# A change to a kernel

A Trainium2 kernel in raw Bass. Each change is traced through the code before it is run; then its result is given, and at the end why.

## The inputs

From the reference program:

~~~python
D_MODEL = 1024
BATCH = 1
SEQ = 256
DEPTH = 1
N_MIXERS = 4
CHUNK = 64
CONV_K = 5
PLE_DIM = 256
GDN_QK_HEADS = 8
GDN_V_HEADS = 16
GDN_HEAD_DIM = 128
GDN_KEY_WIDTH = GDN_QK_HEADS * GDN_HEAD_DIM
GDN_VAL_WIDTH = GDN_V_HEADS * GDN_HEAD_DIM
GDN_CONV_CH = 2 * GDN_KEY_WIDTH + GDN_VAL_WIDTH
GDN_IN = GDN_CONV_CH + GDN_VAL_WIDTH + 4 * GDN_V_HEADS
M2_D_INNER = 2 * D_MODEL
M2_HEAD_DIM = 64
M2_HEADS = M2_D_INNER // M2_HEAD_DIM
M2_GROUPS = 4
M2_HEADS_PER_GROUP = M2_HEADS // M2_GROUPS
M2_STATE = 128
M2_CONV_CH = M2_D_INNER + 2 * M2_GROUPS * M2_STATE
M2_IN = M2_D_INNER + M2_CONV_CH + 2 * M2_HEADS
HG_EXPAND = 128
HG_HEADS = D_MODEL // HG_EXPAND
HG_WIDTH = HG_HEADS * HG_EXPAND
HG_IN = 5 * HG_WIDTH
GLA_HEADS = 4
GLA_KEY_WIDTH = D_MODEL // 2
GLA_VAL_WIDTH = D_MODEL
GLA_K = GLA_KEY_WIDTH // GLA_HEADS
GLA_V = GLA_VAL_WIDTH // GLA_HEADS
GLA_GATE_RANK = 16
GLA_GATE_TEMP = 16.0
GLA_IN = 2 * GLA_KEY_WIDTH + 2 * GLA_VAL_WIDTH + 2 * GLA_GATE_RANK
def setup_inputs(seed=0):
    out = dict(first_inputs(seed))
    for name, value in second_inputs(seed + 1).items():
        if name != "x":
            out[name + "_2"] = value
    return out
def setup_inputs(seed=0):
    import zlib
    import numpy as np
    out = dict(_drawn_inputs(seed))
    spreads = {}
    factors = {'gdn_norm_w': 2.805,
     'moe_b_group': 8.0,
     'moe_b_router': 4.663,
     'e_norm_2': 2.729,
     'e_g_head_2': 4.725,
     'e_s_pool_2': 5.519,
     'o_norm_2': 3.845,
     'o_g_kv_2': 8.0,
     'o_g_q_2': 8.0,
     'o_g_k_2': 8.0}
    for name, (base, spread) in spreads.items():
        noise = np.random.default_rng([zlib.crc32(name.encode()), seed]).standard_normal(out[name].shape)
        drawn = base * np.exp(spread * noise) if base else spread * noise
        out[name] = jnp.asarray(drawn.astype(out[name].dtype))
    for name, factor in factors.items():
        out[name] = (out[name] * factor).astype(out[name].dtype)
    return out
~~~

## The kernel

This version passes the check below. Parts that the changes do not touch are left out, as marked.

~~~python
from contextlib import contextmanager
import numpy as np
import concourse.bass as bass
from concourse import mybir
F32 = mybir.dt.float32
ALU = mybir.AluOpType
ACT = mybir.ActivationFunctionType
AX = mybir.AxisListType.X
P = 128
T = 256
NT = T // P
D = 1024
KT = D // P
UC = 256
QKH, VH, HD = 8, 16, 128
REP = VH // QKH
TAPS = 5
EXPERTS, TOPK, HID, GROUPS = 32, 2, 256, 4
EPG = EXPERTS // GROUPS
AH, AD = 4, 256
POOL_WINDOWS = (2, 4, 8, 16)
CH, CD = 16, 64
IH, IDIM = 4, 64
SEL = 64
BUCKETS, MAXDIST = 32, 128
ALPHA = 2.0 ** 0.25
BIG = 1e30
LEVELS = (1, 2, 4, 8, 16, 32, 64)
NSLOT = 6
TAKEN = -2.0 ** 126
ARENA = 27500
U_GDN = 0
U_GOUT = U_GDN + 3 * QKH
U_MOE = U_GOUT + 8
U_PE = U_MOE + 3 * EXPERTS
U_POOL = U_PE + 5
U_EIN = U_POOL + 1
U_EOUT = U_EIN + 28
U_OIN = U_EOUT + 8
U_UK = U_OIN + 10
U_OOUT = U_UK + 2
UNITS = U_OOUT + 4
F_ENORM, F_ONORM, F_HEAD, F_POOL, F_KV, F_Q, F_K = 0, 8, 16, 24, 32, 34, 35
FEATS = 36
class Point:
    def __init__(self, line, value, loop):
        self.line, self.value, self.loop = line, value, loop
    def before(self):
        return Point(self.line, self.value - self.loop.per[self.line.name], self.loop)
    def at(self):
        if self.loop is None:
            return self.value
        per = self.loop.per.get(self.line.name, 0)
        if self.loop.open:
            return self.loop.i * per + self.value if per else self.value
        return self.value + (self.loop.n - 1) * per
class Loop:
    def __init__(self, n, i, per):
        self.n, self.i, self.per, self.open = n, i, per, True
class Line:
    def __init__(self, prog, name, step=1):
        self.prog, self.name, self.step, self.count = prog, name, step, 0
        self.sem = prog.nc.alloc_semaphore(name)
        prog.lines.append(self)
    def mark(self, ins):
        ins.then_inc(self.sem, self.step)
        self.count += self.step
        return Point(self, self.count, self.prog.loop)
    def now(self):
        return Point(self, self.count, self.prog.loop)
class Prog:
    def __init__(self, nc, per):
        self.nc, self.per, self.loop, self.lines, self.found, self.seen = nc, per, None, [], {}, {}
        self.pe, self.act, self.dve, self.pool = (Line(self, n) for n in ("pe", "act", "dve", "pool"))
    def need(self, engine, *points):
        for p in points:
            if p is None:
                continue
            key = (engine.engine, p.line.name, id(p.loop))
            if self.seen.get(key, -1) >= p.value:
                continue
            self.seen[key] = p.value
            engine.wait_ge(p.line.sem, p.at())
    def barrier(self):
        for e in (self.nc.tensor, self.nc.scalar, self.nc.vector, self.nc.gpsimd):
            self.need(e, *(l.now() for l in (self.pe, self.act, self.dve, self.pool)))
    @contextmanager
    def fori(self, name, n):
        starts = self.starts = {l.name: l.count for l in self.lines}
        per = self.per.get(name, {})
        with self.nc.Fori(0, n, 1) as i:
            self.loop = Loop(n, i, per)
            self.seen = {}
            yield i
            self.loop.open = False
        self.found[name] = {l.name: l.count - starts[l.name] for l in self.lines}
        for l in self.lines:
            l.count = starts[l.name] + n * (l.count - starts[l.name])
        self.loop = None
        self.seen = {}
def constants():
    r = np.arange(P)
    i, j = r[:, None], r[None, :]
    eye = (i == j).astype(np.float32)
    upto = [i <= j, i >= j]
    behind = [i > j, i < j]
    keep = [i >= j, i <= j]
    def level(b):
        return (i // (2 * b) == j // (2 * b)) & ((i // b) % 2 == 1) & ((j // b) % 2 == 0)
    def four(fwd, bwd):
        return np.stack([fwd, fwd, bwd, bwd], 1).astype(np.float32)
    t = np.arange(T)
    late = np.stack([t[None, :] > P * n + r[:, None] for n in range(NT)], 1)
    window = []
    for w in POOL_WINDOWS:
        back = t[None, :] - t[:, None]
        window.append(((back >= 0) & (back < w)) / np.minimum(t + 1, w)[None, :] - (back == 0))
    window = np.stack(window).reshape(len(POOL_WINDOWS), NT, P, T).transpose(2, 0, 1, 3)
    dist = np.maximum(np.arange(2 * T) - (T - 1), 0)
    half = BUCKETS // 2
    far = half + (np.log(np.maximum(dist, 1).astype(np.float32) / np.float32(half))
                  / np.float32(np.log(MAXDIST / half)) * np.float32(BUCKETS - half)).astype(np.int32)
    bucket = np.where(dist < half, dist, np.minimum(far, BUCKETS - 1))
    onehot = np.zeros((P, 2 * T))
    onehot[bucket, np.arange(2 * T)] = 1
    common = {
        "ident": eye, "ones": np.ones((P, P)), "upto_all": i <= j,
        "columns": np.tile(np.array([1e-6, 1e-5, 0.5 * -np.log(HD), 1.0, -1.0, 0, 0, 0]), (P, 1)),
        "rank4": np.tile(np.arange(4, 0, -1), (P, NT)), "rank8": np.tile(np.arange(8, 0, -1), (P, NT)),
    }
    delta = {
        "upto": np.stack(upto, 1), "behind": np.stack(behind, 1),
        "bars": four(~keep[0], ~keep[1]) * BIG,
        "levels_t": np.stack([four(level(b).T, level(b)) for b in LEVELS], 1),
        "level1": four(level(1), level(1).T),
        "ident4": four(eye, eye),
    }
    late = {"late": late * BIG, "onehot": onehot}
    flat = lambda g: {k: np.ascontiguousarray(v.reshape(P, -1).astype(np.float32)) for k, v in g.items()}
    return {"common": flat(common), "delta": flat(delta), "late": flat(late), "pool": flat({"window": window})}
def const_map(group):
    at, out = 0, {}
    for k, v in constants()[group].items():
        out[k] = (at, v.shape[1])
        at += v.shape[1]
    return out, at
class Build:
    def __init__(self, nc, ins, out, per, upto=99, dbg=None):
        self.nc, self.ins, self.out, self.dbg = nc, ins, out, dbg
        self.p = p = Prog(nc, per)
        self.pe, self.act, self.dve, self.pool = p.pe, p.act, p.dve, p.pool
        self.need = p.need
        for engine, line in ((nc.tensor, p.pe), (nc.scalar, p.act), (nc.vector, p.dve), (nc.gpsimd, p.pool)):
            engine.sem_inc(line.sem, 1024)
            line.count = 1024
        self.ps = nc.alloc_psum_tensor("ps", [P, 8, 512], F32)
        self.slots = nc.alloc_sbuf_tensor("slots", [P, NSLOT, KT, UC], F32)
        self.arrived = [Line(p, f"slot{s}_arrived", 16) for s in range(NSLOT)]
        self.last = {}
        self.small = Line(p, "small_arrived", 16)
        self.scratch_done = Line(p, "bias_rows_stored", 16)
        self.stored = Line(p, "output_stored", 16)
        self.bias_rows = nc.dram_tensor("bias_rows", (CH, 2 * T), F32, kind="Internal").ap()
        self.x = nc.alloc_sbuf_tensor("x", [P, NT, D], F32)
        self.xt = nc.alloc_sbuf_tensor("xt", [P, KT, T], F32)
        self.yt = nc.alloc_sbuf_tensor("yt", [P, 16, T], F32)
        cm, n = const_map("common")
        self.cst = nc.alloc_sbuf_tensor("cst", [P, n], F32)
        self.c = {k: self.cst[:, a:a + m] for k, (a, m) in cm.items()}
        self.arena = nc.alloc_sbuf_tensor("arena", [P, ARENA], F32)
        self.top = 0
        self.stages(upto)
    def alloc(self, name, shape):
        n = int(np.prod(shape[1:]))
        v = self.arena[:shape[0], self.top:self.top + n]
        self.top += n
        assert self.top <= ARENA, (name, self.top)
        if len(shape) > 2:
            names = "abcd"[:len(shape) - 1]
            v = v.rearrange(f"p ({' '.join(names)}) -> p {' '.join(names)}",
                            **{k: m for k, m in zip(names, shape[1:])})
        return v
    def fresh(self):
        self.p.barrier()
        self.top = 0
    def consts(self, group, at=None):
        cm, n = const_map(group)
        v = self.alloc(group, [P, n]) if at is None else at[:, 0:n]
        self.load(v, self.ins["c_" + group])
        self.c.update({k: v[:, a:a + m] for k, (a, m) in cm.items()})
    def load(self, dst, src, queue=None):
        return self.small.mark((queue or self.nc.scalar).dma_start(dst, src))
    def bank(self, b, n=512, at=0):
        return self.ps[:, b, at:at + n]
    def refill(self, slot, unit, point):
        self.need(self.nc.sync, point)
        return self.arrived[slot].mark(self.nc.sync.dma_start(self.slots[:, slot], self.ins["wu"][unit]))
    def stages(self, upto):
        I = self.ins
        self.load(self.cst[:, :], I["c_common"])
        self.load(self.xt[:, :, :], I["xt"])
        for s in range(3):
            self.refill(s, U_GDN + s, None)
        self.refill(3, U_GOUT + 3, None)
        self.load(self.x[:, :, :], I["x"].rearrange("a (n p) d -> p (a n) d", p=P))
        self.gdn()
# ... lines 207 to 220 left out
    def gdn(self):
        nc, I, p, need, c = self.nc, self.ins, self.p, self.need, self.c
        pe, act, dve, pool = self.pe, self.act, self.dve, self.pool
        A, V, G, M = nc.scalar, nc.vector, nc.gpsimd, nc.tensor
        al = self.alloc
# ... lines 226 to 228 left out
        dtb = al("dtb", [P, 32])
        cw = al("cw", [P, QKH, 4 * TAPS])
        nw = al("gdn_nw", [P, 1])
        self.load(wab[:, :, :], I["wab"])
# ... lines 233 to 235 left out
        ready = self.load(nw[:, :], I["gdn_norm_w"].rearrange("a (p b) -> (a p) b", b=1))
# ... lines 237 to 243 left out
        GC, BE, BG, GS = range(4)
        gate = al("gate", [P, 4, 2 * NT, VH])
# ... lines 246 to 273 left out
        up = c["upto"].rearrange("p (d i) -> p d i", d=2)
# ... lines 275 to 291 left out
        NI = 4
# ... lines 293 to 301 left out
        sc = al("sc", [P, 4, 2 * NT, REP])
        gb, dm, am, an = (al(n, mats) for n in ("gb", "dm", "am", "an"))
        at, att, mt, X, XT = (al(n, mats) for n in ("at", "att", "mt", "X", "XT"))
        vn = al("vn", mats)
        er, qd, kdec, S = (al(n, [P, NI, P]) for n in ("er", "qd", "kdec", "S"))
# ... lines 307 to 314 left out
        ident = c["ident"]
# ... lines 316 to 318 left out
        class Next:
            raw_done = {}
            def __init__(nx, h, note):
                nx.h, nx.note, nx.ops, nx.copied = h, note, [], []
                nx.behind = note
# ... lines 324 to 340 left out
            def taps(nx):
                nx.t1 = dve.mark(V.tensor_copy(
                    cwh[:, :], cw[:, bass.ds(nx.h, 1), :].rearrange("p a b -> p (a b)")
                    if not isinstance(nx.h, int) else cw[:, nx.h, :]))
                need(V, nx.t1)
            def conv(nx, tap, pair):
                if tap == 0:
                    need(V, nx.copied[2 * pair], nx.copied[2 * pair + 1])
                for s in (2 * pair, 2 * pair + 1):
                    src, w = raw[:, s, tap:tap + T], cwh[:, s * TAPS + tap:s * TAPS + tap + 1]
                    if tap == 0:
                        q = dve.mark(V.tensor_scalar(cn[:, s], src, w, None, ALU.mult))
                    else:
                        need(V, nx.last[s])
                        q = dve.mark(V.scalar_tensor_tensor(cn[:, s], src, w, cn[:, s], ALU.mult, ALU.add))
                    nx.last[s] = q
# ... lines 357 to 380 left out
        def head(i, nx):
# ... lines 382 to 384 left out
            G_ = (lambda j: nx.group(j)) if nx else (lambda j: None)
# ... lines 386 to 617 left out
    def col(self, k):
        return self.c["columns"][:, k:k + 1]
    def project(self, name, first, units, halves, lhs, evac, skip=0):
        M, pe = self.nc.tensor, self.pe
        groups = 4 // halves
# ... lines 623 to 643 left out
        with self.p.fori(name, n) as i:
# ... lines 645 to 647 left out
            for cg in range(groups):
                self.note(name, f"bank{cg}", free[cg])
    def norm_rows(self, src, sq, width, eps, st, center=False):
        A, V, act, dve = self.nc.scalar, self.nc.vector, self.act, self.dve
        for t in range(NT):
            if center:
# ... lines 654 to 656 left out
                self.need(V, q)
                q = dve.mark(V.tensor_scalar(src[:, t], src[:, t], st[:, 2 + t:3 + t], None, ALU.subtract))
                self.need(A, q)
            q = act.mark(A.activation(sq[:, t], src[:, t], ACT.Square, accum_out=st[:, t:t + 1]))
        self.need(A, q)
        q = act.mark(A.activation(st[:, 0:NT], st[:, 0:NT], ACT.Ln, scale=1.0 / width, bias=self.col(eps)))
        self.need(A, q)
        return act.mark(A.activation(st[:, 0:NT], st[:, 0:NT], ACT.Exp, scale=-0.5))
    def turn(self, src, dst, ktiles, ready, banks, scale=None):
        M, A = self.nc.tensor, self.nc.scalar
        free = [None] * len(banks)
        self.need(M, *ready)
        for g in range(ktiles // 2):
            b = g % len(banks)
            self.need(M, free[b])
            for k in range(2):
                for t in range(NT):
                    q = M.transpose(self.bank(banks[b], P, (2 * k + t) * P),
                                    src[:, t, (2 * g + k) * P:(2 * g + k + 1) * P], self.c["ident"])
            q = self.pe.mark(q)
            self.need(A, q)
            if scale is None:
                free[b] = self.act.mark(A.activation(
                    dst[:, 2 * g:2 * g + 2, :], self.bank(banks[b]).rearrange("p (k t) -> p k t", k=2), ACT.Copy))
            else:
                for k in range(2):
                    free[b] = self.act.mark(A.activation(
                        dst[:, 2 * g + k, :], self.bank(banks[b], T, k * T), ACT.Copy, scale=scale(2 * g + k)))
        return free[b]
    def layer_norm(self, row, st, sq, gb):
        V, dve = self.nc.vector, self.dve
        q = self.norm_rows(self.x, sq, D, 1, st, center=True)
        self.need(V, q, gb[1])
        for t in range(NT):
            q = dve.mark(V.scalar_tensor_tensor(self.x[:, t], self.x[:, t], st[:, t:t + 1], gb[0][:, row],
                                                ALU.mult, ALU.mult))
            self.need(V, q)
            q = dve.mark(V.tensor_tensor(self.x[:, t], self.x[:, t], gb[0][:, 2 + row], ALU.add))
        return q
    def moe(self):
        nc, I, p, need, c = self.nc, self.ins, self.p, self.need, self.c
        pe, act, dve, pool = self.pe, self.act, self.dve, self.pool
        A, V, M = nc.scalar, nc.vector, nc.tensor
        self.fresh()
        al = self.alloc
        rows = al("rows", [P, 4, D])
        wr = al("w_route", [P, KT, GROUPS + EXPERTS])
        br = al("b_route", [P, GROUPS + EXPERTS])
        st = al("st", [P, 4])
        sq = al("sq", [P, NT, D])
        self.load(wr[:, :, :], I["w_route"])
        self.load(br[:, :], I["b_route"].to_broadcast([P, GROUPS + EXPERTS]))
        self.load(rows[:, 0:2], I["ln_g"][0].unsqueeze(0).to_broadcast([P, 2, D]))
        loaded = self.load(rows[:, 2:4], I["ln_b"][0].unsqueeze(0).to_broadcast([P, 2, D]))
        for s in (4, 5):
            self.refill(s, U_MOE + s, None)
        def add(cg, b, q):
            need(V, q)
            cols = bass.ds(cg * UC, UC)
            return dve.mark(V.scalar_tensor_tensor(
                self.x[:, :, cols], self.x[:, :, cols], ALPHA, self.bank(b).rearrange("p (t n) -> p t n", t=NT),
                ALU.mult, ALU.add))
        self.project("delta_out", U_GOUT, 8, 2, self.yt, add)
        need(V, dve.now())
        q = self.layer_norm(0, st, sq, (rows, loaded))
        q = self.turn(self.x, self.xt, KT, [q], [0, 1])
        NG = GROUPS + EXPERTS
        lg = al("lg", [P, NT, NG])
        comb = al("comb", [P, NT, GROUPS, EPG])
        m = al("m", [P, NT, 8])
        g1 = al("g1", [P, NT, GROUPS])
        e1, e2, o1, o2 = (al(n, [P, NT, EPG]) for n in ("e1", "e2", "o1", "o2"))
        need(M, q, loaded)
        for t in range(NT):
            for k in range(KT):
                q = M.matmul(self.bank(2, NG, t * NG), self.xt[:, k, t * P:(t + 1) * P], wr[:, k, :],
                             start=(k == 0), stop=(k == KT - 1), skip_group_check=True)
        q = pe.mark(q)
        need(V, q)
        def v(ins):
            need(V, dve.mark(ins))
        def first_of(o, x, mx, rank, n):
            v(V.tensor_tensor(o, x, mx.to_broadcast([P, NT, n]), ALU.is_equal))
            v(V.tensor_tensor(o, o, rank, ALU.mult))
            v(V.tensor_reduce(m[:, :, 7], o, AX, ALU.max))
            v(V.tensor_tensor(o, o, m[:, :, 7].unsqueeze(2).to_broadcast([P, NT, n]), ALU.is_equal))
        r4 = c["rank4"].rearrange("p (t n) -> p t n", t=NT)
        r8 = c["rank8"].rearrange("p (t n) -> p t n", t=NT)
        gl = lg[:, :, 0:GROUPS]
        v(V.tensor_tensor(lg[:, :, :], self.bank(2, NT * NG).rearrange("p (t n) -> p t n", t=NT),
                          br[:, :].unsqueeze(1).to_broadcast([P, NT, NG]), ALU.add))
        v(V.tensor_reduce(m[:, :, 0], gl, AX, ALU.max))
        v(V.tensor_tensor(e1[:, :, 0:GROUPS], gl, m[:, :, 0].unsqueeze(2).to_broadcast([P, NT, GROUPS]), ALU.subtract))
        q = dve.now()
        need(A, q)
        ex = act.mark(A.activation(e1[:, :, 0:GROUPS], e1[:, :, 0:GROUPS], ACT.Exp))
        first_of(g1[:, :, :], gl, m[:, :, 0].unsqueeze(2), r4, GROUPS)
        need(V, ex)
        v(V.tensor_reduce(m[:, :, 1], e1[:, :, 0:GROUPS], AX, ALU.add))
        v(V.reciprocal(m[:, :, 1], m[:, :, 1]))
        v(V.memset(e1[:, :, :], 0.0))
        el = lg[:, :, GROUPS:].rearrange("p t (g e) -> p t g e", g=GROUPS)
        for g in range(GROUPS):
            v(V.tensor_tensor(e2[:, :, :], el[:, :, g], g1[:, :, g:g + 1].to_broadcast([P, NT, EPG]), ALU.mult))
            v(V.tensor_tensor(e1[:, :, :], e1[:, :, :], e2[:, :, :], ALU.add))
        v(V.tensor_reduce(m[:, :, 2], e1[:, :, :], AX, ALU.max))
        first_of(o1[:, :, :], e1[:, :, :], m[:, :, 2].unsqueeze(2), r8, EPG)
        v(V.scalar_tensor_tensor(e2[:, :, :], o1[:, :, :], -BIG, e1[:, :, :], ALU.mult, ALU.add))
        v(V.tensor_reduce(m[:, :, 3], e2[:, :, :], AX, ALU.max))
        first_of(o2[:, :, :], e2[:, :, :], m[:, :, 3].unsqueeze(2), r8, EPG)
        v(V.tensor_tensor(m[:, :, 4], m[:, :, 3], m[:, :, 2], ALU.subtract))
        need(A, dve.now())
        ex = act.mark(A.activation(m[:, :, 4], m[:, :, 4], ACT.Exp))
        need(V, ex)
        v(V.tensor_scalar(m[:, :, 5], m[:, :, 4], 1.0, None, ALU.add))
        v(V.reciprocal(m[:, :, 5], m[:, :, 5]))
        v(V.tensor_tensor(m[:, :, 5], m[:, :, 5], m[:, :, 1], ALU.mult))
        v(V.tensor_tensor(m[:, :, 6], m[:, :, 5], m[:, :, 4], ALU.mult))
        v(V.tensor_tensor(o1[:, :, :], o1[:, :, :], m[:, :, 5].unsqueeze(2).to_broadcast([P, NT, EPG]), ALU.mult))
        v(V.tensor_tensor(o2[:, :, :], o2[:, :, :], m[:, :, 6].unsqueeze(2).to_broadcast([P, NT, EPG]), ALU.mult))
        v(V.tensor_tensor(o1[:, :, :], o1[:, :, :], o2[:, :, :], ALU.add))
        for g in range(GROUPS):
            v(V.tensor_tensor(comb[:, :, g], o1[:, :, :], g1[:, :, g:g + 1].to_broadcast([P, NT, EPG]), ALU.mult))
        FT = HID // P
        sg = al("sg", [P, 2, NT, HID])
        hh = al("hh", [P, 2, NT, HID])
        ht = al("ht", [P, 2, FT, T])
        cs = al("cs", [P, NT, 2])
        zero = al("zero", [P, P])
        v(V.memset(zero[:, :], 0.0))
        v(V.memset(ht[:, :, :, :], 0.0))
        down = lambda s: self.slots[:, s].rearrange("p a b -> p (a b)").rearrange("p (f n) -> p f n", f=FT)
        need(M, dve.now(), act.now())
        for b in range(4):
            q = M.matmul(self.bank(4 + b), zero[:, :], self.x[:, b // 2, (b % 2) * 512:(b % 2 + 1) * 512],
                         start=True, stop=False, skip_group_check=True)
        def down_product(e, s):
            need(M, self.arrived[s].now())
            for b in range(4):
                for f in range(FT):
                    q = M.matmul(self.bank(4 + b), ht[:, e, f, (b // 2) * P:(b // 2 + 1) * P],
                                 down(s)[:, f, (b % 2) * 512:(b % 2 + 1) * 512], start=False, stop=True,
                                 skip_group_check=True)
            return pe.mark(q)
        combv = comb[:, :, :, :].rearrange("p t g e -> p t (g e)")
        with p.fori("experts", EXPERTS // 2) as i:
            need(V, self.behind("experts", "gate_read1"))
            sc = dve.mark(V.tensor_copy(cs[:, :, :], combv[:, :, bass.ds(i * 2, 2)]))
            need(V, sc)
            for e in range(2):
                gate, up = 3 * e, 3 * e + 1
                need(M, self.arrived[gate].now(), self.arrived[up].now())
                if e == 0:
                    need(M, self.behind("experts", "gate_read1"))
                else:
                    need(M, gu_read)
                gu = []
                for t in range(NT):
                    for n, s in ((0, gate), (1, up)):
                        for k in range(KT):
                            q = M.matmul(self.bank(t, HID, n * HID), self.xt[:, k, t * P:(t + 1) * P],
                                         self.slots[:, s, k, :], start=(n == 0 and k == 0),
                                         stop=(k == KT - 1), skip_group_check=True)
                    gu.append(pe.mark(q))
                self.refill(gate, i * 6 + (U_MOE + 6 + gate), gu[1])
                self.refill(up, i * 6 + (U_MOE + 6 + up), gu[1])
                for t in range(NT):
                    need(A, gu[t], self.behind("experts", f"gate_read{e}"))
                    q = act.mark(A.activation(sg[:, e, t], self.bank(t, HID), ACT.Silu))
                    need(V, q, gu[t], self.behind("experts", f"turned{e}"))
                    gu_read = dve.mark(V.scalar_tensor_tensor(hh[:, e, t], self.bank(t, HID, HID), cs[:, t, e:e + 1],
                                                              sg[:, e, t], ALU.mult, ALU.mult))
                self.note("experts", f"gate_read{e}", gu_read)
                if e == 0:
                    need(M, self.behind("experts", "ht1"))
                    q = down_product(1, 5)
                    self.refill(5, i * 6 + (U_MOE + 5), q)
                else:
                    need(M, hq)
                    q = down_product(0, 2)
                    self.refill(2, i * 6 + (U_MOE + 8), q)
                need(M, gu_read, self.behind("experts", f"ht{e}"))
                for f in range(FT):
                    for t in range(NT):
                        q = M.transpose(self.bank(2 + e, P, (f * NT + t) * P), hh[:, e, t, f * P:(f + 1) * P], c["ident"])
                q = pe.mark(q)
                self.note("experts", f"turned{e}", q)
                need(A, q)
                hq = act.mark(A.activation(ht[:, e], self.bank(2 + e).rearrange("p (f t) -> p f t", f=FT), ACT.Copy))
                self.note("experts", f"ht{e}", hq)
        need(M, hq)
        q = down_product(1, 5)
        self.refill(5, U_POOL, q)
        need(V, q)
        for t in range(NT):
            q = dve.mark(V.scalar_tensor_tensor(
                self.x[:, t].rearrange("p (a n) -> p a n", a=2), self.x[:, t].rearrange("p (a n) -> p a n", a=2),
                ALPHA, self.ps[:, 4 + 2 * t:6 + 2 * t], ALU.mult, ALU.add))
        need(V, q)
        self.layer_norm(1, st, sq, (rows, loaded))
    def chain(self):
        def v(ins):
            q = self.dve.mark(ins)
            self.need(self.nc.vector, q)
            return q
        return v
    def embed(self):
        nc, I, need = self.nc, self.ins, self.need
        pe, act, dve = self.pe, self.act, self.dve
        A, V, M = nc.scalar, nc.vector, nc.tensor
        self.fresh()
        pt = self.alloc("pt", [P, 2, T])
        sg = self.alloc("sg", [P, 4, NT, UC])
        loaded = self.load(pt[:, :, :], I["pt"])
        t = self.turn(self.x, self.xt, KT, [dve.now()], [0, 1])
        need(M, t, loaded, self.arrived[4].now())
        wp = self.slots[:, 4].rearrange("p a b -> p (a b)").rearrange("p (f n) -> p f n", f=2)
        for cg in range(4):
            for t in range(NT):
                for f in range(2):
                    q = M.matmul(self.bank(4 + cg, UC, t * UC), pt[:, f, t * P:(t + 1) * P],
                                 wp[:, f, cg * UC:(cg + 1) * UC], start=(f == 0), stop=(f == 1),
                                 skip_group_check=True)
        pq = pe.mark(q)
        def gate(cg, b, q):
            need(A, q)
            q = act.mark(A.activation(sg[:, cg], self.bank(b).rearrange("p (t n) -> p t n", t=NT), ACT.Sigmoid))
            need(V, q, pq)
            r = dve.mark(V.tensor_tensor(sg[:, cg], sg[:, cg],
                                         self.bank(4 + cg).rearrange("p (t n) -> p t n", t=NT), ALU.mult))
            need(V, r)
            xc = self.x[:, :, cg * UC:(cg + 1) * UC]
            dve.mark(V.tensor_tensor(xc, xc, sg[:, cg], ALU.add))
            return q
        self.project("embed", U_PE, 4, 1, self.xt, gate, skip=2)
    def even(self):
        nc, I, p, need, c = self.nc, self.ins, self.p, self.need, self.c
        pe, act, dve = self.pe, self.act, self.dve
        A, V, M = nc.scalar, nc.vector, nc.tensor
        self.fresh()
        al = self.alloc
        self.consts("pool", self.slots[:, 4].rearrange("p a b -> p (a b)"))
        self.consts("late")
        ecw = al("ecw", [P, 16, 4])
# ... lines 901 to 904 left out
        self.load(wif[:, :, :], I["w_if"])
        self.load(bif[:, :], I["e_b_if_2"].to_broadcast([P, 2 * AH]))
        loaded = self.load(feat[:, :], I["feat"])
        fcol = lambda at: (lambda k: feat[:, at + k:at + k + 1])
        st = al("st", [P, 4])
        qk = al("qk", [P, 16, T])
        pj = al("pj", [P, 5, NT, D])
        mark = self.top
# ... lines 913 to 918 left out
        need(A, loaded)
        self.turn(xn, self.xt, KT, [q], [0, 1], fcol(F_ENORM))
        self.p.barrier()
        self.top = mark
# ... lines 923 to 960 left out
        def keep(cg, b, q):
            need(A, q)
            return act.mark(A.activation(pjv[:, bass.ds((cg // 4) * 2, 2), bass.ds((cg % 4) * UC, UC)],
                                         self.bank(b).rearrange("p (t n) -> p t n", t=NT), ACT.Copy))
        self.project("even_in", U_EIN + 8, 20, 1, self.xt, keep)
        VS, OS, ZA, US, ZB = range(5)
# ... lines 967 to 1109 left out
    def odd(self):
        nc, I, p, need, c = self.nc, self.ins, self.p, self.need, self.c
        pe, act, dve = self.pe, self.act, self.dve
        A, V, M = nc.scalar, nc.vector, nc.tensor
        self.fresh()
        al = self.alloc
# ... lines 1116 to 1145 left out
        def keep(cg, b, q):
            need(A, q)
            return act.mark(A.activation(pqv[:, bass.ds((cg // 4) * 2, 2), bass.ds((cg % 4) * UC, UC)],
                                         self.bank(b).rearrange("p (t n) -> p t n", t=NT), ACT.Copy))
# ... lines 1150 to 1209 left out
        for src, dst, at in ((pq[:, 0], qT, F_Q), (kk, kT, F_K)):
# ... lines 1211 to 1316 left out
    def bias_src(self, t):
        return bass.AP(self.bias_rows.tensor, t * P, [[1, P], [2 * T, CH], [1, T]])
    def add_to_x(self, cg, b, q):
        self.need(self.nc.vector, q)
        cols = self.x[:, :, bass.ds(cg * UC, UC)]
        return self.dve.mark(self.nc.vector.tensor_tensor(
            cols, cols, self.bank(b).rearrange("p (t n) -> p t n", t=NT), ALU.add))
    def all_before(self, loop, line):
        q = self.behind(loop, line.name)
        for e in (self.nc.tensor, self.nc.scalar, self.nc.vector):
            self.need(e, q)
    def note(self, loop, name, point):
        base = self.p.starts[point.line.name]
        self.p.found.setdefault("notes", {})[(loop, name)] = (point.line.name, point.value - base)
        self.last[(loop, name)] = point
    def behind(self, loop, name):
        if self.p.loop is None:
            return self.last.get((loop, name))
        got = self.p.per.get("notes", {}).get((loop, name))
        if got is None:
            return None
        line = next(l for l in self.p.lines if l.name == got[0])
        return Point(line, self.p.starts[line.name] + got[1] - self.p.loop.per[line.name], self.p.loop)
    def finish_debug(self, t):
        self.need(self.nc.sync, self.dve.now(), self.act.now())
        q = self.small.mark(self.nc.sync.dma_start(self.dbg, t[:, :, :]))
        self.need(self.nc.sync, q)
def pack_units(w, rows_of_tiles=None):
    K, N = w.shape
    return w.reshape(K // D, KT, P, N // UC, UC).transpose(0, 3, 2, 1, 4)
def layout(I):
    A = {}
# ... lines 1349 to 1356 left out
        heads.append(np.stack([pack_units(q)[0, 0] for q in parts]))
    cols = lambda w: pack_units(w)[0]
    halves = lambda w: pack_units(w).transpose(1, 0, 2, 3, 4).reshape(-1, P, KT, UC)
    wide = lambda w: w.reshape(2, P, D).transpose(1, 0, 2).reshape(P, KT, UC)
# ... lines 1361 to 1384 left out
    A["feat"] = np.concatenate([feat(I["e_norm_2"][0]), feat(I["o_norm_2"][0]), feat(I["e_g_head_2"][0]),
                                feat(I["e_s_pool_2"][0]), feat(I["o_g_kv_2"][0]),
                                feat(np.tile(I["o_g_q_2"][0], 2)), feat(np.tile(I["o_g_k_2"][0], 2))], 1)
# ... lines 1388 to 1390 left out
    cw = np.stack([q.reshape(TAPS, QKH, HD), k.reshape(TAPS, QKH, HD),
                   v.reshape(TAPS, QKH, 2, HD)[:, :, 0], v.reshape(TAPS, QKH, 2, HD)[:, :, 1]], 2)
# ... lines 1393 to 1395 left out
KEEP = ["x", "gdn_a_log", "gdn_dt_bias", "gdn_norm_w", "ln_g", "ln_b", "e_b_if_2", "rel_bias_2"]
def arrays_of(inputs):
    I = {k: np.asarray(v) for k, v in inputs.items()}
    A = layout(I)
    for k in KEEP:
        A[k] = I[k]
    for g, v in constants().items():
        A["c_" + g] = np.concatenate(list(v.values()), 1)
    return {k: np.ascontiguousarray(v) for k, v in A.items()}
def program(nc, shapes, per, upto=99, dbg=None):
    ins = {k: nc.dram_tensor("in_" + k, s, F32, kind="ExternalInput").ap() for k, s in shapes.items()}
    out = nc.dram_tensor("out", (1, T, D), F32, kind="ExternalOutput").ap()
    d = nc.dram_tensor("dbg", dbg, F32, kind="ExternalOutput").ap() if dbg else None
    return Build(nc, ins, out, per, upto, d).p.found
def kernel(**inputs):
    import concourse.bacc as bacc
    from concourse.bass_utils import run_bass_kernel_spmd
    A = arrays_of(inputs)
    shapes = {k: v.shape for k, v in A.items()}
    counts = {}
    for _ in range(2):
        nc = bacc.Bacc("TRN2", target_bir_lowering=False, num_devices=1)
        counts = program(nc, shapes, counts)
    r = run_bass_kernel_spmd(nc, [{"in_" + k: v for k, v in A.items()}], core_ids=[0])
    return r.results[0]["out"]
~~~

## The check

Each version is built for the chip and then run in the instruction-level simulator with its race detector on. The run must end, and the outputs must be finite and agree with the reference within bounds. A version can fail by a data race, a semaphore race, a deadlock, NaN or inf, wrong values, a read of memory that it has not written, or a refusal by the build. The simulator fills memory that was never written with NaN and refuses most reads of bytes that still belong to an earlier tile. The race detector takes semaphore waits and drains, with what follows from them, as order. Queue order serves between TensorE's matmuls and transposes, except in the row-tile case below; on another engine it does not order a compute instruction's write after an earlier compute instruction's read, whatever the distance. It also counts as data races, when nothing orders them, two engines on one PSUM bank and 32-partition quadrant, reads included; two matmuls from different row tiles of one tiling mode into one bank and quadrant; and two Pool instructions in which different Q7 cores both read or both write the same 16 partitions, the cores being counted from each operand's start partition. A wait on an engine's compute instruction covers its earlier compute instructions. Most reads of SBUF or PSUM bytes last written under another tensor's name are refused, padding included.

## Change 1, to the kernel above

~~~diff
--- before.py
+++ after.py
@@ -5,7 +5,7 @@
 F32 = mybir.dt.float32
 ALU = mybir.AluOpType
 ACT = mybir.ActivationFunctionType
-AX = mybir.AxisListType.X
+AX, AXY = mybir.AxisListType.X, mybir.AxisListType.XY
 P = 128
 T = 256
 NT = T // P
@@ -21,6 +21,7 @@
 POOL_WINDOWS = (2, 4, 8, 16)
 CH, CD = 16, 64
 IH, IDIM = 4, 64
+CAP = 64
 SEL = 64
 BUCKETS, MAXDIST = 32, 128
 ALPHA = 2.0 ** 0.25
@@ -98,6 +99,22 @@
             l.count = starts[l.name] + n * (l.count - starts[l.name])
         self.loop = None
         self.seen = {}
+    @contextmanager
+    def only_if(self, flag):
+        nc = self.nc
+        self.need(nc.sync, self.dve.now())
+        value = nc.values_load(flag, min_val=0, max_val=P)
+        starts = {l.name: l.count for l in self.lines}
+        with nc.If(value != 0):
+            yield
+            for e in (nc.tensor, nc.scalar, nc.vector, nc.gpsimd, nc.sync):
+                self.need(e, *(l.now() for l in self.lines if l.count != starts[l.name]))
+        owner = {"pe": nc.tensor, "act": nc.scalar, "dve": nc.vector, "pool": nc.gpsimd}
+        with nc.Else():
+            for l in self.lines:
+                if l.count != starts[l.name]:
+                    owner.get(l.name, nc.sync).sem_inc(l.sem, l.count - starts[l.name])
+        self.seen = {}
 def constants():
     r = np.arange(P)
     i, j = r[:, None], r[None, :]
@@ -126,6 +143,7 @@
     common = {
         "ident": eye, "ones": np.ones((P, P)), "upto_all": i <= j,
         "columns": np.tile(np.array([1e-6, 1e-5, 0.5 * -np.log(HD), 1.0, -1.0, 0, 0, 0]), (P, 1)),
+        "places": np.tile(np.arange(1, CAP + 1), (P, 1)),
         "rank4": np.tile(np.arange(4, 0, -1), (P, NT)), "rank8": np.tile(np.arange(8, 0, -1), (P, NT)),
     }
     delta = {
@@ -157,6 +175,8 @@
         self.slots = nc.alloc_sbuf_tensor("slots", [P, NSLOT, KT, UC], F32)
         self.arrived = [Line(p, f"slot{s}_arrived", 16) for s in range(NSLOT)]
         self.last = {}
+        self.spill = nc.alloc_sbuf_tensor("spill", [P, 1], mybir.dt.int32)
+        self.spilled = Line(p, "spilled_weights_arrived", 16)
         self.small = Line(p, "small_arrived", 16)
         self.scratch_done = Line(p, "bias_rows_stored", 16)
         self.stored = Line(p, "output_stored", 16)
@@ -723,6 +743,7 @@
         NG = GROUPS + EXPERTS
         lg = al("lg", [P, NT, NG])
         comb = al("comb", [P, NT, GROUPS, EPG])
+        sel = al("sel", [P, NT, GROUPS, EPG])
         m = al("m", [P, NT, 8])
         g1 = al("g1", [P, NT, GROUPS])
         e1, e2, o1, o2 = (al(n, [P, NT, EPG]) for n in ("e1", "e2", "o1", "o2"))
@@ -772,82 +793,196 @@
         v(V.reciprocal(m[:, :, 5], m[:, :, 5]))
         v(V.tensor_tensor(m[:, :, 5], m[:, :, 5], m[:, :, 1], ALU.mult))
         v(V.tensor_tensor(m[:, :, 6], m[:, :, 5], m[:, :, 4], ALU.mult))
+        for g in range(GROUPS):
+            v(V.tensor_tensor(sel[:, :, g], o1[:, :, :], g1[:, :, g:g + 1].to_broadcast([P, NT, EPG]), ALU.mult))
+            v(V.tensor_tensor(e2[:, :, :], o2[:, :, :], g1[:, :, g:g + 1].to_broadcast([P, NT, EPG]), ALU.mult))
+            v(V.tensor_tensor(sel[:, :, g], sel[:, :, g], e2[:, :, :], ALU.add))
+        need(M, dve.now())
+        selv = sel[:, :, :, :].rearrange("p t g e -> p t (g e)")
+        M.matmul(self.bank(3, EXPERTS), c["upto_all"], selv[:, 0], start=True, stop=True, skip_group_check=True)
+        M.matmul(self.bank(3, EXPERTS, EXPERTS), c["ones"], selv[:, 0], start=True, stop=False, skip_group_check=True)
+        counted = pe.mark(M.matmul(self.bank(3, EXPERTS, EXPERTS), c["upto_all"], selv[:, 1], start=False, stop=True,
+                                   skip_group_check=True))
         v(V.tensor_tensor(o1[:, :, :], o1[:, :, :], m[:, :, 5].unsqueeze(2).to_broadcast([P, NT, EPG]), ALU.mult))
         v(V.tensor_tensor(o2[:, :, :], o2[:, :, :], m[:, :, 6].unsqueeze(2).to_broadcast([P, NT, EPG]), ALU.mult))
         v(V.tensor_tensor(o1[:, :, :], o1[:, :, :], o2[:, :, :], ALU.add))
         for g in range(GROUPS):
             v(V.tensor_tensor(comb[:, :, g], o1[:, :, :], g1[:, :, g:g + 1].to_broadcast([P, NT, EPG]), ALU.mult))
         FT = HID // P
-        sg = al("sg", [P, 2, NT, HID])
-        hh = al("hh", [P, 2, NT, HID])
-        ht = al("ht", [P, 2, FT, T])
-        cs = al("cs", [P, NT, 2])
+        combv = comb[:, :, :, :].rearrange("p t g e -> p t (g e)")
+        place = al("place", [P, NT, EXPERTS + 2])
+        rest = al("rest", [P, NT, EXPERTS])
+        cw, cp = (al(n, [P, NT, 2]) for n in ("cw", "cp"))
+        sb, sw = (al(n, [P, NT, 2, CAP]) for n in ("sb", "sw"))
+        xg = al("xg", [P, KT, 2 * CAP])
+        sg, ht = (al(n, [P, 2, FT, CAP]) for n in ("sg", "ht"))
+        dt = al("dt", [P, KT, 2 * CAP])
+        og = al("og", [P, D])
+        swt = al("swt", [P, NT, P])
         zero = al("zero", [P, P])
+        need(V, counted)
+        v(V.memset(place[:, :, EXPERTS:], 0.0))
+        v(V.tensor_tensor(place[:, :, 0:EXPERTS], self.bank(3, NT * EXPERTS).rearrange("p (t n) -> p t n", t=NT),
+                          selv, ALU.mult))
+        v(V.tensor_scalar(rest[:, :, :], place[:, :, 0:EXPERTS], CAP + 0.5, None, ALU.is_ge))
+        v(V.tensor_reduce(m[:, 0, 0:1], rest[:, :, :], AXY, ALU.max))
+        v(V.tensor_tensor(rest[:, :, :], rest[:, :, :], combv, ALU.mult))
+        need(M, dve.now())
+        q = pe.mark(M.matmul(self.bank(1, 1), c["ones"], m[:, 0, 0:1], start=True, stop=True))
+        need(V, q)
+        v(V.tensor_copy(self.spill[:, 0:1], self.bank(1, 1)))
         v(V.memset(zero[:, :], 0.0))
-        v(V.memset(ht[:, :, :, :], 0.0))
-        down = lambda s: self.slots[:, s].rearrange("p a b -> p (a b)").rearrange("p (f n) -> p f n", f=FT)
+        v(V.memset(dt[:, :, :], 0.0))
+        v(V.memset(swt[:, :, :], 0.0))
+        down = lambda w: w.rearrange("p a b -> p (a b)").rearrange("p (f n) -> p f n", f=FT)
+        wide = lambda w: w.unsqueeze(3).to_broadcast([P, NT, 2, CAP])
+        places = c["places"].unsqueeze(1).unsqueeze(1).to_broadcast([P, NT, 2, CAP])
+        half = lambda b: self.bank(b).rearrange("p (k s) -> p k s", k=KT // 2)
+        def gather(ready):
+            need(M, ready)
+            q = []
+            for k in range(KT):
+                for t in range(NT):
+                    w = M.matmul(self.bank(2 + k // 4, P, k % 4 * P), self.x[:, t, k * P:(k + 1) * P],
+                                 sb[:, t].rearrange("p e s -> p (e s)"), start=(t == 0), stop=(t == NT - 1),
+                                 skip_group_check=True)
+                if k % 4 == 3:
+                    q.append(pe.mark(w))
+            need(A, q[0])
+            a = act.mark(A.activation(xg[:, 0:4], half(2), ACT.Copy))
+            need(V, q[1])
+            return q[1], a, dve.mark(V.tensor_copy(xg[:, 4:8], half(3)))
+        def turn_results(ready):
+            need(M, *ready)
+            q = []
+            for k in range(KT):
+                w = M.transpose(self.bank(k // 4, P, k % 4 * P), dt[:, k], c["ident"])
+                if k % 4 == 3:
+                    q.append(pe.mark(w))
+            need(A, q[0])
+            need(V, q[1])
+            return (act.mark(A.activation(og[:, 0:512], self.bank(0), ACT.Copy)),
+                    dve.mark(V.tensor_copy(og[:, 512:], self.bank(1))))
+        def scatter(ready):
+            need(M, *ready)
+            for b in range(4):
+                q = M.matmul(self.bank(4 + b), swt[:, b // 2], og[:, b % 2 * 512:(b % 2 + 1) * 512], start=False,
+                             stop=True, skip_group_check=True)
+            return pe.mark(q)
+        v(V.tensor_tensor(sb[:, :, :, :], places, wide(place[:, :, 0:2]), ALU.is_equal))
         need(M, dve.now(), act.now())
         for b in range(4):
-            q = M.matmul(self.bank(4 + b), zero[:, :], self.x[:, b // 2, (b % 2) * 512:(b % 2 + 1) * 512],
-                         start=True, stop=False, skip_group_check=True)
-        def down_product(e, s):
-            need(M, self.arrived[s].now())
-            for b in range(4):
-                for f in range(FT):
-                    q = M.matmul(self.bank(4 + b), ht[:, e, f, (b // 2) * P:(b // 2 + 1) * P],
-                                 down(s)[:, f, (b % 2) * 512:(b % 2 + 1) * 512], start=False, stop=True,
-                                 skip_group_check=True)
-            return pe.mark(q)
-        combv = comb[:, :, :, :].rearrange("p t g e -> p t (g e)")
+            M.matmul(self.bank(4 + b), zero[:, :], self.x[:, b // 2, (b % 2) * 512:(b % 2 + 1) * 512],
+                     start=True, stop=False, skip_group_check=True)
+        gathered = gather(dve.now())
+        p.barrier()
         with p.fori("experts", EXPERTS // 2) as i:
-            need(V, self.behind("experts", "gate_read1"))
-            sc = dve.mark(V.tensor_copy(cs[:, :, :], combv[:, :, bass.ds(i * 2, 2)]))
-            need(V, sc)
+            later = lambda name: self.behind("experts", name)
+            need(V, later("gathered"), later("sw_turned"), later("xg_v"))
+            need(V, dve.mark(V.tensor_copy(cw[:, :, :], combv[:, :, bass.ds(i * 2, 2)])))
+            swq = dve.mark(V.tensor_tensor(sw[:, :, :, :], sb[:, :, :, :], wide(cw[:, :, :]), ALU.mult))
+            cpq = dve.mark(V.tensor_copy(cp[:, :, :], place[:, :, bass.ds(i * 2 + 2, 2)]))
+            need(V, swq, cpq)
+            sbq = dve.mark(V.tensor_tensor(sb[:, :, :, :], places, wide(cp[:, :, :]), ALU.is_equal))
+            hq = []
             for e in range(2):
                 gate, up = 3 * e, 3 * e + 1
-                need(M, self.arrived[gate].now(), self.arrived[up].now())
+                need(M, self.arrived[gate].now(), self.arrived[up].now(), later("xg_a"), later("xg_v"))
+                for n in range(2 * FT):
+                    for k in range(KT):
+                        q = M.matmul(self.bank(2 + e, CAP, n * CAP),
+                                     self.slots[:, 3 * e + n // FT, k, n % FT * P:(n % FT + 1) * P],
+                                     xg[:, k, e * CAP:(e + 1) * CAP], start=(k == 0), stop=(k == KT - 1),
+                                     skip_group_check=True)
+                q = pe.mark(q)
+                self.refill(gate, i * 6 + (U_MOE + 6 + gate), q)
+                self.refill(up, i * 6 + (U_MOE + 6 + up), q)
+                halves = self.bank(2 + e, 2 * FT * CAP).rearrange("p (z f s) -> p z f s", z=2, f=FT)
+                need(A, q, later(f"ht{e}"))
+                a = act.mark(A.activation(sg[:, e], halves[:, 0], ACT.Silu))
+                need(V, a, later(f"down{e}"))
+                hq.append(dve.mark(V.tensor_tensor(ht[:, e], halves[:, 1], sg[:, e], ALU.mult)))
+                self.note("experts", f"ht{e}", hq[e])
                 if e == 0:
-                    need(M, self.behind("experts", "gate_read1"))
+                    ogq = turn_results([later("dt_a"), later("dt_v")])
+            scatter(ogq)
+            need(M, swq)
+            for t in range(NT):
+                q = M.transpose(self.bank(1, P, t * P), sw[:, t].rearrange("p e s -> p (e s)"), c["ident"])
+            tq = pe.mark(q)
+            self.note("experts", "sw_turned", tq)
+            need(A, tq)
+            swtq = act.mark(A.activation(swt[:, :, :], self.bank(1, T).rearrange("p (t s) -> p t s", t=NT), ACT.Copy))
+            for e in range(2):
+                s = 3 * e + 2
+                need(M, hq[e], self.arrived[s].now())
+                if e == 1:
+                    need(M, swtq)
+                for k in range(KT):
+                    for f in range(FT):
+                        q = M.matmul(self.bank(e, CAP, k * CAP), down(self.slots[:, s])[:, f, k * P:(k + 1) * P],
+                                     ht[:, e, f], start=(f == 0), stop=(f == FT - 1), skip_group_check=True)
+                q = pe.mark(q)
+                self.note("experts", f"down{e}", q)
+                self.refill(s, i * 6 + (U_MOE + 6 + s), q)
+                src = self.bank(e).rearrange("p (k s) -> p k s", k=KT)
+                if e == 0:
+                    need(A, q)
+                    dta = act.mark(A.activation(dt[:, :, 0:CAP], src, ACT.Copy))
+                    need(M, hq[1])
+                    gathered = gather(sbq)
                 else:
-                    need(M, gu_read)
-                gu = []
+                    need(V, q)
+                    dtv = dve.mark(V.tensor_copy(dt[:, :, CAP:], src))
+            for name, point in (("gathered", gathered[0]), ("xg_a", gathered[1]), ("xg_v", gathered[2]),
+                                ("dt_a", dta), ("dt_v", dtv)):
+                self.note("experts", name, point)
+        q = scatter(turn_results([dta, dtv]))
+        self.refill(5, U_POOL, q)
+        p.barrier()
+        wb = al("wb", [P, 3, KT, UC])
+        sd, hd = (al(n, [P, NT, HID]) for n in ("sd", "hd"))
+        hdt = al("hdt", [P, FT, T])
+        cr = al("cr", [P, NT, 1])
+        with p.only_if(self.spill[0:1, 0:1]):
+            with p.fori("spilled", EXPERTS) as i:
+                later = lambda name: self.behind("spilled", name)
+                need(nc.sync, later("downed"))
+                for z in range(3):
+                    wq = self.spilled.mark(nc.sync.dma_start(wb[:, z], I["wu"][i * 3 + (U_MOE + z)]))
+                need(V, later("hidden"))
+                crq = dve.mark(V.tensor_copy(cr[:, :, :], rest[:, :, bass.ds(i, 1)]))
+                need(M, wq, later("hidden"))
                 for t in range(NT):
-                    for n, s in ((0, gate), (1, up)):
+                    for n in range(2):
                         for k in range(KT):
-                            q = M.matmul(self.bank(t, HID, n * HID), self.xt[:, k, t * P:(t + 1) * P],
-                                         self.slots[:, s, k, :], start=(n == 0 and k == 0),
-                                         stop=(k == KT - 1), skip_group_check=True)
-                    gu.append(pe.mark(q))
-                self.refill(gate, i * 6 + (U_MOE + 6 + gate), gu[1])
-                self.refill(up, i * 6 + (U_MOE + 6 + up), gu[1])
+                            q = M.matmul(self.bank(t, HID, n * HID), self.xt[:, k, t * P:(t + 1) * P], wb[:, n, k, :],
+                                         start=(k == 0), stop=(k == KT - 1), skip_group_check=True)
+                q = pe.mark(q)
+                need(A, q, later("hidden"))
                 for t in range(NT):
-                    need(A, gu[t], self.behind("experts", f"gate_read{e}"))
-                    q = act.mark(A.activation(sg[:, e, t], self.bank(t, HID), ACT.Silu))
-                    need(V, q, gu[t], self.behind("experts", f"turned{e}"))
-                    gu_read = dve.mark(V.scalar_tensor_tensor(hh[:, e, t], self.bank(t, HID, HID), cs[:, t, e:e + 1],
-                                                              sg[:, e, t], ALU.mult, ALU.mult))
-                self.note("experts", f"gate_read{e}", gu_read)
-                if e == 0:
-                    need(M, self.behind("experts", "ht1"))
-                    q = down_product(1, 5)
-                    self.refill(5, i * 6 + (U_MOE + 5), q)
-                else:
-                    need(M, hq)
-                    q = down_product(0, 2)
-                    self.refill(2, i * 6 + (U_MOE + 8), q)
-                need(M, gu_read, self.behind("experts", f"ht{e}"))
+                    a = act.mark(A.activation(sd[:, t], self.bank(t, HID), ACT.Silu))
+                need(V, a, crq)
+                for t in range(NT):
+                    h = dve.mark(V.scalar_tensor_tensor(hd[:, t], self.bank(t, HID, HID), cr[:, t], sd[:, t],
+                                                        ALU.mult, ALU.mult))
+                self.note("spilled", "hidden", h)
+                need(M, h)
                 for f in range(FT):
                     for t in range(NT):
-                        q = M.transpose(self.bank(2 + e, P, (f * NT + t) * P), hh[:, e, t, f * P:(f + 1) * P], c["ident"])
+                        q = M.transpose(self.bank(2, P, (f * NT + t) * P), hd[:, t, f * P:(f + 1) * P], c["ident"])
                 q = pe.mark(q)
-                self.note("experts", f"turned{e}", q)
                 need(A, q)
-                hq = act.mark(A.activation(ht[:, e], self.bank(2 + e).rearrange("p (f t) -> p f t", f=FT), ACT.Copy))
-                self.note("experts", f"ht{e}", hq)
-        need(M, hq)
-        q = down_product(1, 5)
-        self.refill(5, U_POOL, q)
-        need(V, q)
+                a = act.mark(A.activation(hdt[:, :, :], self.bank(2).rearrange("p (f t) -> p f t", f=FT), ACT.Copy))
+                need(M, a)
+                for b in range(4):
+                    for f in range(FT):
+                        q = M.matmul(self.bank(4 + b), hdt[:, f, (b // 2) * P:(b // 2 + 1) * P],
+                                     down(wb[:, 2])[:, f, (b % 2) * 512:(b % 2 + 1) * 512], start=False, stop=True,
+                                     skip_group_check=True)
+                q = pe.mark(q)
+                self.note("spilled", "downed", q)
+        need(V, pe.now())
         for t in range(NT):
             q = dve.mark(V.scalar_tensor_tensor(
                 self.x[:, t].rearrange("p (a n) -> p a n", a=2), self.x[:, t].rearrange("p (a n) -> p a n", a=2),
~~~

### Trace

1. The diff in order.
   - `AX, AXY`, `CAP = 64`: a two-axis reduce name and a constant.
   - `only_if`: a runtime branch. Its Else raises the same semaphores by the skipped counts.
   - `places` adds 64 columns to `cst`. `spill` (int32 [P,1]) and the line `spilled_weights_arrived` are new.
   - `sel` and three counting matmuls go into bank 3.
   - The old `sg`, `hh`, `ht`, `cs` give way to `place`, `rest`, `cw`, `cp`, `sb`, `sw`, `xg`, `sg`, `ht`, `dt`, `og`, `swt`. A spill flag goes through bank 1.
   - The helpers `gather` (banks 2, 3), `turn_results` (banks 0, 1) and `scatter` (banks 4 to 7) are new.
   - The expert loop is rewritten with refills of slots 0 to 5, and a tail scatter and `refill(5, U_POOL, q)` follow.
   - A conditional loop of 32 spilled experts uses `wb`, `sd`, `hd`, `hdt`, `cr`.

2. Counting. `c["upto_all"]` as lhsT gives prefix counts for token tile 0 in columns 0 to 31. Columns 32 to 63 take `c["ones"]` with start=True, then the tile 1 prefix with start=False. The second start clears the bank's bits, but columns 0 to 31 are finished and keep their data. The third matmul finds its bits set and adds. DVE reads the bank after `need(V, counted)`. Places are 1 to 256, and zero where unselected.

3. Padding experts. `place` has 34 columns. Trip 0 reads 2:4, trip 7 reads 16:18 and trip 15 reads 32:34. The last pair was zeroed by `V.memset(place[:, :, EXPERTS:], 0.0)`, so it is written and matches no place.

4. Flag. `rest` is 1 where place is at least 64.5, reduced over XY to [P,1] and summed by ones, so the count is at most 128 = P. `rest` is scaled by `combv` only after the reduce. Bank 1's earlier reader is the ScalarE copy of `turn`, and PE waited on it through `need(M, q, loaded)`. This closes.

5. Gather. x[tokens, features] against `sb` yields features by slots, four k blocks of 128 columns per bank. ScalarE reads bank 2 and DVE reads bank 3, each after its bank's mark. `zero`, `dt` and `swt` are set before PE waits on `dve.now()`. A barrier precedes the loop, so trip 0's behind-points, at or below the start counts, are met.

6. DVE head of a trip. Does `sb` change while PE or DVE reads it? `later("gathered")` covers PE's gather, and `need(V, swq, cpq)` covers the multiply on DVE. `cp` is rewritten after `later("xg_v")`, a DVE mark later than `sbq`. `sw` waits for `sw_turned`. Each hazard has a wait.

7. Gate and up. PE writes bank 2+e after `xg_a` and `xg_v`. ScalarE reads the first half, and DVE reads the second after `a`, so the two never share the bank at once. `sg` is guarded by `ht{e}`, `ht` by `down{e}`. The later gather into banks 2 and 3 has `need(M, hq[1])`, and DVE had waited for both Silu reads.

8. Banks 0 and 1. `turn_results` waits on `dt_a`, `dt_v`. ScalarE and DVE drain banks 0 and 1, and `scatter(ogq)` makes PE wait for both. The `sw` transposes fill bank 1, ScalarE reads it, and `need(M, swtq)` precedes the down product for e=1 there. The e=0 product uses bank 0. `swt` is overwritten after `tq`, later on PE than the scatter that read the old value. Trip 0 scatters zeros; trip 7 scatters experts 12 and 13; the pair 30 and 31 falls to the tail.

9. Accumulators. Banks 4 to 7 start once with the zero matmul, and every later matmul there has start=False. `swt` [slots, tokens] against `og` [slots, features] gives the right rows.

10. Slot refills. For slot 5 the loop issues `self.refill(s, i * 6 + (U_MOE + 6 + s), q)` with s=5. Trip 0 loads U_MOE+11, for trip 1. Trip 7 loads U_MOE+53, for trip 8. Trip 15 loads U_MOE+101. As U_PE = U_MOE+96 and U_POOL = U_PE+5, this is U_POOL already. Slots 0 to 4 likewise receive U_PE+0 to U_PE+4, the units the old loop left.

11. What follows for slot 5? After the loop comes `q = scatter(turn_results([dta, dtv]))`, then `self.refill(5, U_POOL, q)`, a second DMA write of all of slot 5. In the old code a trailing `down_product(1, 5)` waited on `self.arrived[5].now()` before that refill; the removed block took the wait along.

12. Does any wait cover the trip 15 DMA? The last PE wait on slot 5 is `need(M, hq[e], self.arrived[s].now())` in trip 15, ahead of that refill, so it covers the trip 14 fill. The tail waits only on `dta`, `dtv`, ScalarE and DVE copies, and PE transposes. `refill` makes sync wait on PE's scatter and on no arrival. The new barrier comes after the second issue and names only `pe`, `act`, `dve`, `pool`. Nothing orders the two DMAs' writes except their shared queue.

13. Does the queue order them? The Trainium skill's DMA page says that two DMAs through one engine are not ordered in their writes and that the completion semaphore is the ordering available. Both carry the same bytes, so values would survive, but it is still a write against a write with no wait. The final arrival count needs both DMAs.

14. Branch. Sync waits on `dve.now()` and the other four engines passed the barrier, so `spill` is written before any load of it. Taken or not, pe rises 96, act and dve their own counts, and the weights line 32·48 = 1536. The spilled loop's `wb` rewrite waits on `downed`; on trip 0 that is start+3-3, all earlier PE work. `hd`, `hdt`, `cr` and banks 0 to 2 are covered by `hidden`, `h`, `a` and PE order.

15. Space. The moe arena reaches about 19062 of 27500 columns. `cst` grows by 256 bytes, with no pressure.

16. Weighing. Numerics, banks and branch counts hold. The standing fault is the double fill of slot 5 at the loop's end, present on every schedule because both DMAs are always issued. The forecast is a data race on `slots[:, 5]`; the doubt is whether the detector grants order to DMAs of one queue.

Verdict before the run: it fails with a data race (chance of passing: 27 in 100).

### Result

The version failed with a data race.

~~~text
RaceCondition: Single-core race (core 0)
WRITE(slots) without proper synchronization with prior op WRITE(slots) that updates slot5_arrived to 272, but this WRITE only waited on slot5_arrived >= 256. Both are SDMA packets (numbered per (queue, engine) ring, over the whole run, in the order their producers registered them): prior is packets on HWDGE queue of SP (qSPDynamicHW) engines 0,1,2,3,4,5,6,7,8,9,10,11,12,13,14,15 (#133 on engine 0); current is packets on HWDGE queue of SP (qSPDynamicHW) engines 0,1,2,3,4,5,6,7,8,9,10,11,12,13,14,15 (#134 on engine 0): same ring (engine 0), but no packet from #133 up to (not including) #134 carr [cut]
Prior Instruction I-2581 :  SP DMACopy out=[dt.float32@slots_set+10240:[[12288, 128], [1, 2048]], R64[SP_bcreg0_lo:SP_bcreg0_hi]] in=[dt.float32@in_wu_set:R[SP_tmp_2579][[2048, 128], [1, 2048]], R64[SP_bcreg0_lo:SP_bcreg0_hi]] queue=qSPDynamicHW mode=Copy oob_is_err=True cce_op=AluOpType.bypass single_packet=False ant_dge_precooked=True  update:S[slot5_arrived]+=16
Current Instruction I-2617 :  SP DMACopy wait:S[pe]>=1614 out=[dt.float32@slots_set+10240:[[12288, 128], [1, 2048]]] in=[dt.float32@in_wu_set+34865152:[[2048, 128], [1, 2048]]] queue=qSPDynamicHW mode=Copy oob_is_err=True cce_op=AluOpType.bypass single_packet=False ant_dge_precooked=True  update:S[slot5_arrived]+=16
~~~

## Trying a fix

Steps 10 to 12 found it: trip 15's refill takes `slot5_arrived` to 272, while the only wait, at 256, covers trip 14's fill. I-2617 is the tail `refill(5, U_POOL, q)`, its unit, 34865152 / 262144 = 133, is `U_POOL`, and by step 10 trip 15's refill brings `U_POOL` already, so that line is superfluous.

~~~diff
--- before.py
+++ after.py
@@ -938,6 +938,5 @@
                                 ("dt_a", dta), ("dt_v", dtv)):
                 self.note("experts", name, point)
-        q = scatter(turn_results([dta, dtv]))
-        self.refill(5, U_POOL, q)
+        scatter(turn_results([dta, dtv]))
         p.barrier()
         wb = al("wb", [P, 3, KT, UC])
~~~

Slot 5 keeps one fill at the loop's end, with unit U_MOE + 101 = `U_POOL`, and later waits follow the counter at 272. Sync loses its wait on the tail scatter, but the spilled loop's `downed` wait on trip 0 restores it before `wb` is written. The remaining doubt is the conditional loop and the later stages, which the first failure kept from being checked, and the left-out readers of slot 5, which likely wait on its line. Chance of passing: 77 in 100.

The patched version passed the check.

The run confirms that one fill of slot 5 at the loop's end suffices and that nothing hidden behind the race fails on the branch that the check took; which way `only_if` went is not printed. The patched version was not run on a chip. It cures the fault by removing the overlapping write and gives up no part of the change. The cause's "the only wait, at 256" is false: PE waits on `slot5_arrived` in every trip, from 16 up, and 256 is the last. The forecast's "likely" about slot 5's later readers is a guess at left-out lines.

## Why change 1 failed

The deciding rule is in the message and on the Trainium skill's DMA page: a shared ring does not order one DMA's write after another's, and the completion semaphore does. Before the change, the last fill in the loop brought unit 127, and `down_product(1, 5)` waited for its arrival before the tail refill.

On a chip the overlap is real, but both DMAs carry identical bytes. A reader waiting on the full count of 288 would find the right data, so likely only the checker objects (not run; the pool consumer's lines are left out).

The trace in hindsight. The forecast before the failing run was right, and steps 10 to 12 decided it. The recount confirms the 19062 arena columns of step 15, and the spilled loop's 96 `pe` increments and 1536 on the weights line of step 14. The doubt in step 16, whether the detector grants order to DMAs of one queue, is settled for these two writes: the message names the same ring and still reports a race. Step 13's remark that the values would survive agrees with the printed source offset. The trace named no second fault, and the patched version showed none.

To carry over. When a loop's refill schedule shifts and a tail consumer is removed, compute the unit and slot of the last trip's refill. Then check that any later refill of that slot is ordered after the full arrival count of the earlier one, by its own wait or through an engine that waited for it, as PE did in `down_product(1, 5)`. A shared DMA queue gives no write order. If the earlier fill already brings the wanted unit, the later refill can go.
